# A change to a kernel

A Trainium2 kernel in Tile. Each change is traced through the code before it is run; then its result is given, and at the end why.

## The inputs

From the reference program:

~~~python
D_MODEL = 1024
BATCH = 1
SEQ = 256
DEPTH = 2
GRID_W = 64
NA_HEADS = 8
NA_HEAD_DIM = 64
NA_WIN_R = 8
NA_WIN_C = 16
NA_W = NA_HEADS * NA_HEAD_DIM
MLA_HEADS = 4
MLA_Q_RANK = 384
MLA_KV_RANK = 256
MLA_NOPE = 128
MLA_ROPE = 64
MLA_V = 128
MLA_QK = MLA_NOPE + MLA_ROPE
MLA_W = MLA_HEADS * MLA_V
GQA_HEADS = 8
GQA_KV_HEADS = 2
GQA_HEAD_DIM = 64
GQA_WINDOW = 128
GQA_Q_W = GQA_HEADS * GQA_HEAD_DIM
GQA_KV_W = GQA_KV_HEADS * GQA_HEAD_DIM
BLOCK = 128
N_BRANCH = 3
D_FF = 2816
CONV_W = 3
ROPE_THETA = 10000.0
EPS = 1e-6
NEG_INF = -1e30
IN_SPLITS = (3 * NA_W, MLA_Q_RANK, MLA_KV_RANK, MLA_ROPE, GQA_Q_W, 2 * GQA_KV_W, N_BRANCH * D_MODEL)
IN_W = 3 * NA_W + MLA_Q_RANK + MLA_KV_RANK + MLA_ROPE + GQA_Q_W + 2 * GQA_KV_W + N_BRANCH * D_MODEL
DEEPNORM_ALPHA = (2 * DEPTH) ** 0.25
DEEPNORM_BETA = (8 * DEPTH) ** -0.25
LN_EPS = 1e-5
ROPE_THETA_2 = 500000.0
ROPE_FRACTION = 4
RWKV_HEAD_DIM = 64
RWKV_DIM = D_MODEL // 2
RWKV_HEADS = RWKV_DIM // RWKV_HEAD_DIM
def setup_inputs(seed=0):
    out = dict(first_inputs(seed))
    for name, value in second_inputs(seed + 1).items():
        if name != "x":
            out[name + "_2"] = value
    return out
def setup_inputs(seed=0):
    import zlib
    import numpy as np
    out = dict(_drawn_inputs(seed))
    spreads = {}
    factors = {'b_gate': 8.0,
     'na_rpb': 3.345,
     'mla_qa_g': 8.0,
     'mla_kva_g': 6.646,
     'gqa_sink': 8.0,
     'ab_w_up_2': 8.0,
     'ab_a0_2': 8.0,
     'ab_k_k_2': 59.435,
     'ab_k_a_2': 23.604,
     'ab_lnx_g_2': 28.43,
     'ab_lnx_b_2': 26.437}
    for name, (base, spread) in spreads.items():
        noise = np.random.default_rng([zlib.crc32(name.encode()), seed]).standard_normal(out[name].shape)
        drawn = base * np.exp(spread * noise) if base else spread * noise
        out[name] = __import__('jax').numpy.asarray(drawn.astype(out[name].dtype))
    for name, factor in factors.items():
        out[name] = (out[name] * factor).astype(out[name].dtype)
    return out
~~~

## The kernel

This version passes the check below. Parts that the changes do not touch are left out, as marked.

~~~python
import itertools
import math
from contextlib import ExitStack
import numpy as np
import concourse.bass as bass
import concourse.tile as tile
from concourse import mybir
from concourse._compat import with_exitstack
F32 = mybir.dt.float32
F32R = mybir.dt.float32r
AF = mybir.ActivationFunctionType
OP = mybir.AluOpType
AX = mybir.AxisListType
PSUM = bass.MemoryType.PSUM
P = 128
T = 256
D = 1024
KT = D // P
NEG = -1e30
D_FF = 2816
IN_W = 6080
ALPHA = 4.0 ** 0.25
DECAY = math.exp(-0.5)
C_NAQ, C_NAK, C_NAV = 0, 512, 1024
C_CQ, C_KR = 1536, 2176
C_GQ, C_GKV, C_GATE = 2240, 2752, 3008
R_COLS = 1824
def _layout(parts):
    at, out = 0, {}
    for name, width in parts:
        out[name] = (at, width)
        at += width
    return out, at
CA, CA_W = _layout([("ident", 128), ("cos", 256), ("sin", 256), ("colmask", 64), ("band", 512)])
CB, CB_W = _layout([
# ... lines 36 to 39 left out
CB_RWKV, CB_DIL = CB["dil"][0], CB["cos2"][0]
def _const_a():
    a = np.zeros((P, CA_W), np.float32)
    def put(name, x):
        at, w = CA[name]
        a[:x.shape[0], at:at + w] = x.reshape(x.shape[0], w)
# ... lines 46 to 61 left out
def _const_b():
    a = np.zeros((P, CB_W), np.float32)
    f = np.float32
    def put(name, x):
        at, w = CB[name]
        a[:x.shape[0], at:at + w] = np.asarray(x, f).reshape(x.shape[0], w)
    def both(fn):
        q0 = np.arange(P)[:, None]
        m = [fn(q0, np.arange(P)[None, :]), fn(q0 + P, np.arange(T)[None, :])]
        return np.where(np.concatenate(m, 1), 0.0, NEG).astype(f)
    put("causal", both(lambda i, j: j <= i))
    put("dil", np.concatenate([
        both(lambda i, j: (j <= i) & (i - j <= 128)),
        both(lambda i, j: (j <= i) & ((i - j) % 4 == 0) & (i - j <= 512)),
        both(lambda i, j: (j <= i) & ((i - j) % 16 == 0) & (i - j <= 2048)),
    ], 1))
    s = np.arange(P)[:, None]
# ... lines 79 to 83 left out
    incl = u[:, None] <= u[None, :]
    two = lambda m: np.concatenate([m, m], 0)
    put("strict", -np.kron(np.eye(2), strict))
    put("incl", two(incl))
    def level(b):
        r, c = u[:, None], u[None, :]
        return (r // (2 * b) == c // (2 * b)) & (r % (2 * b) >= b) & (c % (2 * b) < b)
    put("levels", np.concatenate([np.kron(np.eye(2), level(b) + np.eye(64)) for b in (8, 16, 32)], 1))
    at = u[:, None] // 8 == u[None, :] // 8
    put("near", -two(strict & at).astype(f))
    put("eye8", np.arange(P)[:, None] % 8 == np.arange(8)[None, :])
    put("ones8", s // 8 == t // 8)
    half = 16
    inv = (f(500000.0) ** (-np.arange(half, dtype=f) / f(half))).astype(f)
    ang = np.arange(T, dtype=f)[:, None] * inv[None, :]
    cos, sin = np.cos(ang).astype(f).T, np.sin(ang).astype(f).T
    put("cos2", np.concatenate([cos, cos]))
    put("sin2", np.concatenate([-sin, sin]))
    return a
def _f(ap):
    return ap.bitcast(F32)
class Weights:
    def __init__(self, kt, n, parts):
        self.kt, self.n, self.parts = kt, n, parts
    def at(self, i, k, cols):
        return self.parts[k // self.n][i][:, k % self.n, cols]
class Core:
    def __init__(self, ctx, tc):
        self.tc, self.nc = tc, tc.nc
        e = ctx.enter_context
        self.cst = e(tc.tile_pool(name="cst", bufs=1))
        self.wp = e(tc.tile_pool(name="wp", bufs=3))
        self.act = e(tc.tile_pool(name="act", bufs=1))
        self.ps = e(tc.tile_pool(name="ps", bufs=1, space=PSUM))
        self.n_w = 0
    def lin(self, shape=(P, 2, T)):
        return self.ps.tile(list(shape), F32, name="lin", tag="lin", bufs=3)
    def bank(self, tag, shape, bufs=2):
        return self.ps.tile(list(shape), F32, name=tag, tag=tag, bufs=bufs)
    def weights(self, kt, cols, srcs):
        nc = self.nc
        raw = self.wp.tile([P, kt, cols], F32, name="raw", tag="raw", bufs=2)
        for dst, src in srcs:
            nc.sync.dma_start(dst(raw), src)
        n = max(1, 1024 // cols)
        parts = []
        for k0 in range(0, kt, n):
            m = min(n, kt - k0)
            src = raw[:, k0:k0 + m, :]
            hi = self.wp.tile([P, m, cols], F32R, name="whi", tag="whi", bufs=4)
            lo = self.wp.tile([P, m, cols], F32R, name="wlo", tag="wlo", bufs=4)
            nc.scalar.copy(hi, src)
            c = cols * m // 4 // 128 * 128
            s_, h_, l_ = (t.rearrange("p k c -> p (k c)") for t in (src, _f(hi), lo))
            if c:
                nc.gpsimd.tensor_tensor(l_[:, :c], s_[:, :c], h_[:, :c], op=OP.subtract)
            nc.vector.tensor_tensor(l_[:, c:], s_[:, c:], h_[:, c:], op=OP.subtract)
            parts.append((hi, lo))
        return Weights(kt, n, parts)
    def wcols(self, w, k0, kt, c0, cols):
        src = w[k0 * P:(k0 + kt) * P, c0:c0 + cols].rearrange("(k p) n -> p k n", p=P)
        return self.weights(kt, cols, [(lambda r: r, src)])
    def mm3(self, out, w, k, cols, x, xs, first, last, w_moves=False):
        for j, (a, b) in enumerate(((0, 0), (0, 1), (1, 0))):
            a_, b_ = w.at(a, k, cols), x[b][xs]
            if w_moves:
                a_, b_ = b_, a_
            self.nc.tensor.matmul(out, a_, b_, start=first and j == 0, stop=last and j == 2)
    def feat(self, out, w, col, x, k0=0, m=P):
        for k in range(w.kt):
            self.mm3(out, w, k, slice(col, col + m), x, (slice(None), k0 + k, slice(None)), k == 0, k == w.kt - 1)
    def tok(self, out, w, col, cols, x, t, k0=0, first=True, last=True):
        for k in range(w.kt):
            self.mm3(out, w, k, slice(col, col + cols), x, (slice(None), k0 + k, slice(t * P, (t + 1) * P)),
                     first and k == 0, last and k == w.kt - 1, True)
    def both(self, w, x):
        out = [self.bank("lin", (P, T), 3) for _ in range(2)]
        for k in range(w.kt):
            for f in range(2):
                self.mm3(out[f], w, k, slice(f * P, (f + 1) * P), x, (slice(None), k, slice(None)),
                         k == 0, k == w.kt - 1)
        return out
    def split(self, hi, lo, src):
        self.nc.scalar.copy(hi, src)
        self.nc.vector.tensor_tensor(lo, src, _f(hi), op=OP.subtract)
    def split_scaled(self, hi, lo, src, scale):
        nc = self.nc
        nc.scalar.activation(hi, src, AF.Copy, scale=scale)
        nc.vector.scalar_tensor_tensor(lo, src, scale, _f(hi), op0=OP.mult, op1=OP.subtract)
    def token_sums(self, tiles, w=1, sel=None):
        nc = self.nc
        p = self.bank("tr", (P, 2, w))
        sel = self.ones[:, 0:w] if sel is None else sel
        for t in range(2):
            for i, a in enumerate(tiles):
                nc.tensor.matmul(p[:, t, :], a[:, t * P:(t + 1) * P], sel, start=i == 0, stop=i == len(tiles) - 1)
        return p
    def rsqrt(self, sums, n, eps, w=1):
        nc = self.nc
        v = self.act.tile([P, 2, w], F32, name="var", tag="var", bufs=4)
        r = self.act.tile([P, 2, w], F32, name="rnat", tag="rnat", bufs=4)
        nc.vector.tensor_scalar(v, sums, 1.0 / n, eps, op0=OP.mult, op1=OP.add)
        nc.gpsimd.tensor_tensor(r, v, self.mhalf[:, None, 0:w].to_broadcast([P, 2, w]), op=OP.pow)
        return r
    def rows(self, c, name):
        nc = self.nc
        p = self.bank("tr", (P, T))
        for t in range(2):
            nc.tensor.transpose(p[:, t * P:(t + 1) * P], c[:, t, 0:1].to_broadcast([P, P]), self.ident)
        r = self.act.tile([P, T], F32, name=name, tag="rstd", bufs=3)
        nc.scalar.copy(r, p)
        return r
def bc(ap, n):
    return ap[:, None, :].to_broadcast([ap.shape[0], n, ap.shape[1]])
def back(ap):
    dims = [list(d) for d in ap.ap]
    step, n = dims[-1]
    return bass.AP(tensor=ap.tensor, offset=ap.offset + step * (n - 1), ap=dims[:-1] + [[-step, n]])
def cols_of(j):
    return slice(256 * j, 256 * j + 256)
def transpose(k, x, j):
    p = k.bank("tr", (P, 2, T))
    for t in range(2):
        for f in range(2):
            c = (2 * j + f) * P
            k.nc.tensor.transpose(p[:, f, t * P:(t + 1) * P], x[:, t, c:c + P], k.ident)
    return p
class Rms:
    def __init__(self, k, x, g):
        self.k, self.x, self.g = k, x, g
        self.hi = k.act.tile([P, KT, T], F32R, name="hh", tag="hh")
        self.lo = k.act.tile([P, KT, T], F32R, name="hl", tag="hl")
        self.ssq = k.act.tile([P, 2, 4], F32, name="ssq", tag="ssq", bufs=2)
    def feed(self, t, c, part=None):
        k, nc, x = self.k, self.k.nc, self.x
        j = c.start // 256
        xs = x[:, t, c]
        if part is not None:
            nc.vector.tensor_tensor(xs, part, xs, op=OP.add)
        sq = k.act.tile([P, 256], F32, name="sq", tag="sq", bufs=2)
        nc.scalar.activation(sq, xs, AF.Square, accum_out=self.ssq[:, t, j:j + 1])
        if t == 0:
            return
        p = transpose(k, x, j)
        for f in range(2):
            t = 2 * j + f
            k.split_scaled(self.hi[:, t, :], self.lo[:, t, :], p[:, f, :], self.g[:, t:t + 1])
    def end(self, eps=1e-6):
        k = self.k
        s = k.act.tile([P, 2, 1], F32, name="sums", tag="var", bufs=4)
        k.nc.vector.tensor_reduce(s, self.ssq[:, :, None, :], axis=AX.X, op=OP.add)
        self.rn = k.rsqrt(s, D, eps)
        self.r = k.rows(self.rn, "r")
        return self.r
def load_x(k, x):
    xt = k.act.tile([P, 2, D], F32, name="x", tag="x")
    for t in range(2):
        k.nc.sync.dma_start(xt[:, t, :], x[0, t * P:(t + 1) * P, :])
    return xt
def spread(k, v, b):
    k.nc.scalar.dma_start(b, bass.AP(tensor=v.tensor, offset=v.offset, ap=[[0, P], [1, D]]))
    return b
def columns(k, rows, name):
    nc = k.nc
    n = sum(r.shape[0] for r in rows)
    assert n <= P
    cols = k.cst.tile([P, n], F32, name=name)
    nat = k.act.tile([P, P], F32, name="vn", tag="vn", bufs=2)
    out, at = [], 0
    for r in rows:
        m = r.shape[0]
        nc.scalar.dma_start(nat[at:at + m, :], r)
        out.append(cols[:, at:at + m])
        at += m
    p = k.bank("tr", (P, P))
    nc.tensor.transpose(p[:, :n], nat[:n, :], k.ident[:n, :n])
    nc.vector.tensor_copy(cols, p[:, :n])
    return out
def rows_of(v):
    return v.rearrange("(n p) -> n p", p=P)
class First:
    def __init__(self, k, a):
        self.k, self.a = k, a
        self.cols = [{}, {}]
        self.cols[0]["norm1_g"], = columns(k, [rows_of(a["norm1_g"][0])], "cols0")
    def vectors(self):
        k, a = self.k, self.a
        nc = k.nc
        for l in range(2):
            d = self.cols[l]
            names = ["mla_qa_g", "mla_kva_g", "b_gate", "norm2_g", "conv_b"] + ["norm1_g"] * l
            d.update(zip(names, columns(k, [rows_of(a[n][l]) for n in names], f"cols{l}a")))
            w = columns(k, [rows_of(a["conv_w"][l, i]) for i in range(2)], f"cols{l}b")
            w += columns(k, [rows_of(a["conv_w"][l, 2])], f"cols{l}c")
            d["w0"], d["w1"], d["w2"] = w
            s = k.cst.tile([P, 8], F32, name=f"sink{l}")
            g = a["gqa_sink"]
            nc.scalar.dma_start(s, bass.AP(tensor=g.tensor, offset=g.offset + 8 * l, ap=[[0, P], [1, 8]]))
            ns = k.cst.tile([P, 8], F32, name=f"nsink{l}")
            nc.vector.tensor_scalar(ns, s, -1.0, None, op0=OP.mult)
            d["sink"], d["nsink"] = s, ns
    def evac(self, dst, ps, r, n=2, scale=None):
        nc = self.k.nc
        if scale is None:
            nc.vector.tensor_tensor(dst, ps, bc(r, n), op=OP.mult)
        else:
            nc.vector.scalar_tensor_tensor(dst, ps, scale, bc(r, n), op0=OP.mult, op1=OP.mult)
    def transposed(self, p_, rev=False):
        k, nc = self.k, self.k.nc
        tr = k.bank("tr", (P, 2, 2, P))
        for qt in range(2):
            for kt in range(2):
                nc.tensor.transpose(tr[:, kt, qt, :], p_[:, qt, kt * P:(kt + 1) * P], k.ident)
        pt = self.mp.tile([P, 2, 2, P], F32, name="pT", tag="pT", bufs=2)
        if rev:
            nc.scalar.copy(back(pt.rearrange("p k q t -> p k (q t)")), tr.rearrange("p k q t -> p k (q t)"))
        else:
            nc.scalar.copy(pt, tr)
        return pt
    def finish(self, y, wbr_rows=None):
        k, nc = self.k, self.k.nc
        yh = self.mp.tile([P, 4, T], F32R, name="yh", tag="yh", bufs=2)
        yl = self.mp.tile([P, 4, T], F32R, name="yl", tag="yl", bufs=2)
        for qt in range(2):
            tr = k.bank("tr", (P, 4, P))
            for f in range(4):
                nc.tensor.transpose(tr[:, f, :], y[:, qt, f * P:(f + 1) * P], k.ident)
            k.split(yh[:, :, qt * P:(qt + 1) * P], yl[:, :, qt * P:(qt + 1) * P], tr)
        return yh, yl
    def normalise(self, y, pv, qt, h0, n, d, extra=None):
        nc = self.k.nc
        rec = self.mp.tile([P, n], F32, name="rec", tag="rec", bufs=4)
        if extra is None:
            nc.vector.reciprocal(rec, pv[:, :, d])
        else:
            den = self.mp.tile([P, n], F32, name="den", tag="den", bufs=4)
            nc.vector.tensor_tensor(den, pv[:, :, d], extra, op=OP.add)
            nc.vector.reciprocal(rec, den)
        nc.vector.tensor_tensor(
            y[:, qt, h0 * d:(h0 + n) * d].rearrange("p (h d) -> p h d", d=d), pv[:, :, :d],
            rec[:, :, None].to_broadcast([P, n, d]), op=OP.mult)
    def rope(self, i0, n):
        k, nc = self.k, self.k.nc
        rin, sw = self.rin, self.rsw
        for a, b in ((0, 32), (32, 0), (64, 96), (96, 64)):
            nc.sync.dma_start(sw[a:a + 32, i0:i0 + n, :], rin[b:b + 32, i0:i0 + n, :])
        x, s = rin[:, i0:i0 + n, :], sw[:, i0:i0 + n, :]
        nc.gpsimd.tensor_tensor(x, x, bc(k.cos, n), op=OP.mult)
        nc.vector.tensor_tensor(s, s, bc(k.sin, n), op=OP.mult)
        nc.vector.tensor_tensor(x, x, s, op=OP.add)
    def small_rms(self, c, n, w):
        k, nc = self.k, self.k.nc
        sq = self.big((n, T), "csq")
        nc.scalar.activation(sq, c, AF.Square)
        rn = k.rsqrt(k.token_sums([sq[:, i, :] for i in range(n)]), w, 1e-6)
        return k.rows(rn, "rc"), rn
    def mixer(self, l, x, rms, then=None):
        k, nc, a, d = self.k, self.k.nc, self.a, self.cols[l]
        w_in = a["w_in"][l]
        with k.tc.tile_pool(name=f"mix{l}", bufs=1) as mp:
            self.mp = mp
            def big(shape, name, dt=F32):
                return mp.tile([P] + list(shape), dt, name=name, tag="big", bufs=8)
# ... lines 347 to 352 left out
            for i in range(3):
                c0 = C_CQ + 256 * i
                if i < 2:
                    w = k.wcols(w_in, 0, KT, c0, 256)
                else:
                    def src(c, n):
                        return w_in[:, c:c + n].rearrange("(k p) n -> p k n", p=P)
                    w = k.weights(KT, 256, [(lambda t: t[:, :, :192], src(c0, 192)),
                                            (lambda t: t[:, :, 192:], src(C_KR, 64))])
                ps = k.lin()
                k.feat(ps[:, 0, :], w, 0, h)
                k.feat(ps[:, 1, :], w, P, h)
                if r is None:
                    r = rms.end()
                    rn = rms.rn
                    if then:
                        then()
                if i < 2:
                    self.evac(ct[:, 2 * i:2 * i + 2, :], ps, r)
                else:
                    self.evac(ct[:, 4:5, :], ps[:, 0:1, :], r, 1)
                    self.evac(self.rin[:, 2:3, :], ps[:, 1:2, :], r, 1)
            chi = big((5, T), "chi", F32R)
            clo = big((5, T), "clo", F32R)
            for i in range(5):
                g = d["mla_qa_g"][:, i:i + 1] if i < 3 else d["mla_kva_g"][:, i - 3:i - 2]
                k.split_scaled(chi[:, i, :], clo[:, i, :], ct[:, i, :], g)
            rq, _ = self.small_rms(ct[:, 0:3, :], 3, 384)
# ... lines 381 to 385 left out
            vm = mp.tile([P, 2, 4, 129], F32, name="vm")
            nc.gpsimd.memset(vm[:, :, :, 128:129], 1.0)
            cq, ck = (chi[:, 0:3, :], clo[:, 0:3, :]), (chi[:, 3:5, :], clo[:, 3:5, :])
            def heads(src, kt, c0, n):
                return k.weights(kt, 4 * n, [
                    (lambda t, i=i: t[:, i, :].rearrange("p (h c) -> p h c", c=n), src[:, i, :, c0:c0 + n])
                    for i in range(kt)])
            w = heads(wuq, 3, 128, 64)
# ... lines 394 to 416 left out
            for i in range(2):
                srcs = []
                for half in range(2):
                    src = w_in[:, C_GQ + half * 256 + i * 128:C_GQ + half * 256 + i * 128 + 128]
                    srcs.append((half, src))
                w = k.weights(KT, 256, [
                    (lambda t, half=half, j=j: t[:, :, j * 128 + half * 64:j * 128 + half * 64 + 64],
                     src[:, j * 64:(j + 1) * 64].rearrange("(k p) n -> p k n", p=P))
                    for half, src in srcs for j in range(2)])
                ps = k.lin()
                for f in range(2):
# ... lines 428 to 431 left out
            vg = mp.tile([P, 2, 2, 65], F32, name="vg")
            nc.gpsimd.memset(vg[:, :, :, 64:65], 1.0)
            gk = mp.tile([P, 2, P], F32, name="gk")
# ... lines 435 to 445 left out
            y = mp.tile([P, 2, 512], F32, name="y_nat", tag="y_nat", bufs=1)
            sc_ = 192.0 ** -0.5
            for hp in range(2):
                pts = []
                for hh in range(2):
                    hd = 2 * hp + hh
                    rows = slice((hd % 2) * 64, (hd % 2) * 64 + 64)
                    s = k.bank("sc", (P, 2, T))
                    for qt in range(2):
                        q = slice(qt * P, (qt + 1) * P)
                        nc.tensor.matmul(s[:, qt, :], qn[:, hd, q], kn[:, hd, :], start=True, stop=False)
                        nc.tensor.matmul(s[:, qt, :], self.rin[rows, hd // 2, q], self.rin[rows, 2, :],
                                         start=False, stop=True)
                    mx = mp.tile([P, 2], F32, name="mx", tag="mx", bufs=4)
                    nm = mp.tile([P, 2], F32, name="nm", tag="nm", bufs=4)
                    nc.vector.tensor_reduce(mx, s, axis=AX.X, op=OP.max)
                    nc.vector.tensor_scalar(nm, mx, -sc_, None, op0=OP.mult)
                    pr = mp.tile([P, 2, T], F32, name="pr", tag="pr", bufs=3)
# ... lines 464 to 476 left out
            vn = mp.tile([P, 2, 8, 65], F32, name="vn_")
            nc.gpsimd.memset(vn[:, :, :, 64:65], 1.0)
            for dst, c0, sc in ((nq, C_NAQ, 0.125), (nk, C_NAK, None)):
                for j in range(2):
                    w = k.wcols(w_in, 0, KT, c0 + j * 256, 256)
                    ps = k.lin()
                    for f in range(2):
                        k.feat(ps[:, f, :], w, f * P, h)
                    o = dst[:, 2 * j:2 * j + 2, :]
                    self.evac(back(o) if dst is nq else o, ps, r, 2, sc)
            for j in range(2):
                w = k.wcols(w_in, 0, KT, C_NAV + j * 256, 256)
# ... lines 489 to 495 left out
            y = mp.tile([P, 2, 512], F32, name="y_nat", tag="y_nat", bufs=1)
            for kv in range(2):
                rows = slice(kv * 64, kv * 64 + 64)
                nm = mp.tile([P, 2, 4], F32, name="nmg", tag="nmg", bufs=2)
                pvs = None
                pts = []
                for j in range(4):
# ... lines 503 to 507 left out
                    pr = mp.tile([P, 2, T], F32, name="pr", tag="pr", bufs=3)
# ... lines 509 to 515 left out
                    pt = self.transposed(pr)
                    if pvs is None:
                        pvs = [k.bank("pv", (P, 4, 65), 1), k.bank("lin", (P, 4, 65), 3)]
                    for qt in range(2):
# ... lines 520 to 522 left out
                es = mp.tile([P, 2, 4], F32, name="es", tag="es", bufs=2)
# ... lines 524 to 533 left out
            for hg in range(2):
                nab = big((4, 6, 64), "nab")
                for odd in range(2):
                    for j in range(4):
                        src = bass.AP(tensor=rpb.tensor,
                                      offset=rpb.offset + l * 3720 + (hg * 4 + j) * 465 + (4 + odd) * 31 - 48,
                                      ap=[[1, 64], [31, 6], [1, 64]])
                        nc.sync.dma_start(nab[odd * 64:odd * 64 + 64, j, :, :], src)
                nabf = nab.rearrange("p h r c -> p (h r) c")
                nc.gpsimd.tensor_tensor(nabf, nabf, k.colmask[:, None, :].to_broadcast([P, 24, 64]), op=OP.add)
                nabs.append(nab)
            y = mp.tile([P, 2, 512], F32, name="y_nat", tag="y_nat", bufs=1)
            for hg in range(2):
                pvs = None
                for j in range(4):
                    hd = 4 * hg + j
                    rows = slice((hd % 2) * 64, (hd % 2) * 64 + 64)
                    s = k.bank("sc", (P, 2, T))
                    for qt in range(2):
                        nc.tensor.matmul(s[:, qt, :], nq[rows, hd // 2, qt * P:(qt + 1) * P],
                                         nk[rows, hd // 2, :], start=True, stop=True)
                    pr = mp.tile([P, 2, T], F32, name="pr", tag="pr", bufs=3)
                    nm = mp.tile([P, 2], F32, name="nm", tag="nm", bufs=4)
# ... lines 557 to 563 left out
                    pt = self.transposed(pr, True)
                    if pvs is None:
                        pvs = [k.bank("pv", (P, 4, 65), 1), k.bank("lin", (P, 4, 65), 3)]
                    for qt in range(2):
# ... lines 568 to 577 left out
            for j in range(4):
# ... lines 579 to 582 left out
                for t in range(2):
                    nxt.feed(t, cols_of(j), ps[:, t, :])
        return nxt
    def branch(self, l, b, h, r, y, m, first=False, last=False):
# ... lines 587 to 605 left out
        for i in range(2):
            w = k.wcols(w_br, 0, 4, i * 512, 512)
            for j in range(2):
                ps = k.lin()
                for f in range(2):
                    k.feat(ps[:, f, :], w, (2 * j + f) * P, y)
                t = slice(4 * i + 2 * j, 4 * i + 2 * j + 2)
                if first:
                    nc.vector.tensor_tensor(m[:, t, :], ps, g[:, t, :], op=OP.mult)
                else:
                    nc.vector.tensor_tensor(g[:, t, :], ps, g[:, t, :], op=OP.mult)
                    nc.gpsimd.tensor_tensor(m[:, t, :], m[:, t, :], g[:, t, :], op=OP.add)
# ... lines 618 to 621 left out
    def ffn(self, l, x, rms, next_g):
# ... lines 623 to 625 left out
        NF = D_FF // P
        r = None
        with k.tc.tile_pool(name=f"ffn{l}", bufs=1) as fp:
            ah = fp.tile([P, NF, T], F32R, name="ah")
            al = fp.tile([P, NF, T], F32R, name="al")
            us = [fp.tile([P, 2, T + 2], F32, name=f"u{i}") for i in range(4)]
# ... lines 632 to 634 left out
            for j in range(NF // 2):
                cs = []
                for s in range(2):
                    w = k.wcols(w_up, 0, KT, s * D_FF + j * 256, 256)
                    ps = k.lin()
                    for f in range(2):
                        k.feat(ps[:, f, :], w, f * P, h)
                    if r is None:
                        r = rms.end()
                    u = us[(2 * j + s) % 4]
                    self.evac(u[:, :, 1:T + 1], ps, r)
                    c = fp.tile([P, 2, T], F32, name="c", tag="c", bufs=4)
                    for f in range(2):
                        i = s * NF + 2 * j + f
                        nc.scalar.activation(c[:, f, :], u[:, f, 1:T + 1], AF.Identity,
                                             bias=d["conv_b"][:, i:i + 1], scale=d["w1"][:, i:i + 1])
                        nc.vector.scalar_tensor_tensor(c[:, f, :], u[:, f, 0:T], d["w0"][:, i:i + 1], c[:, f, :],
                                                       op0=OP.mult, op1=OP.add)
                        nc.vector.scalar_tensor_tensor(c[:, f, :], u[:, f, 2:T + 2], d["w2"][:, i:i + 1],
                                                       c[:, f, :], op0=OP.mult, op1=OP.add)
                    cs.append(c)
                nc.scalar.activation(cs[1], cs[1], AF.Gelu_apprx_tanh)
                nc.gpsimd.tensor_tensor(cs[0], cs[0], cs[1], op=OP.mult)
                k.split(ah[:, 2 * j:2 * j + 2, :], al[:, 2 * j:2 * j + 2, :], cs[0])
            nxt = Rms(k, x, next_g)
            self.down(k, w_down, NF, (ah, al), nxt.feed)
        return nxt
    @staticmethod
    def down(k, w, nk, act, feed):
        chunks = [(k0, min(8, nk - k0)) for k0 in range(0, nk, 8)]
        for j in range(4):
            ps = [k.bank("sc", (P, 256)), k.bank("lin", (P, 256), 3)]
            ahead = 2 if j == 3 else 1
            groups = [[c] for c in chunks[:-ahead]] + [chunks[-ahead:]]
            for group in groups:
                ws = [k.wcols(w, k0, kt, j * 256, 256) for k0, kt in group]
                for t in range(2):
                    for (k0, kt), wt in zip(group, ws):
                        k.tok(ps[t], wt, 0, 256, act, t, k0, first=k0 == 0, last=k0 + kt == nk)
                    if group is groups[-1]:
                        feed(t, cols_of(j), ps[t])
def setup(k, a):
    nc = k.nc
    ca = k.cst.tile([P, CA_W], F32, name="ca")
    nc.scalar.dma_start(ca[:, 0:P], a["const_a"][:, 0:P])
    k.rest = lambda: nc.scalar.dma_start(ca[:, P:], a["const_a"][:, P:])
    get = lambda n: ca[:, CA[n][0]:CA[n][0] + CA[n][1]]
    k.ident, k.cos, k.sin, k.colmask, k.band = (get(n) for n in ("ident", "cos", "sin", "colmask", "band"))
    k.ones = k.cst.tile([P, P], F32, name="ones")
    nc.gpsimd.memset(k.ones, 1.0)
    k.mhalf = k.cst.tile([P, 8], F32, name="mhalf")
    nc.gpsimd.memset(k.mhalf, -0.5)
class Norm:
    def __init__(self, k, x, g, b, out=None):
        self.k, self.x, self.g, self.b, self.out = k, x, g, b, out
        self.st = [[], []]
        self.alpha = ALPHA
        self.h = None
    def feed(self, t, c, part):
        k, nc = self.k, self.k.nc
        xs = self.x[:, t, c]
        nc.vector.scalar_tensor_tensor(xs, xs, self.alpha, part, op0=OP.mult, op1=OP.add)
        n = c.stop - c.start
        if not self.st[t]:
            self.st[t] = [k.act.tile([P, D // n, 6], F32, name="bst", tag="bst", bufs=2), 0]
        st, i = self.st[t]
        nc.vector.bn_stats(st[:, i, :], xs)
        self.st[t][1] += 1
        if c.stop == D:
            self.end(t)
    def end(self, t):
        k, nc = self.k, self.k.nc
        v = k.act.tile([P, 4], F32, name="mv", tag="mv", bufs=4)
        mu, rn = v[:, 0:1], v[:, 2:3]
        nc.vector.bn_aggr(v[:, 0:2], self.st[t][0])
        nc.vector.tensor_scalar(rn, v[:, 1:2], 1e-5, None, op0=OP.add)
        nc.gpsimd.tensor_tensor(rn, rn, k.mhalf[:, 0:1], op=OP.pow)
        nc.vector.scalar_tensor_tensor(v[:, 3:4], mu, -1.0, rn, op0=OP.mult, op1=OP.mult)
        if self.out is None and self.h is None:
            self.h = [k.act.tile([P, KT, T], F32R, name=n, tag=n) for n in ("hh", "hl")]
        tok = slice(t * P, (t + 1) * P)
        for j in range(4):
            c = cols_of(j)
            xs = self.x[:, t, c]
            if j == 3:
                nc.scalar.activation(xs, xs, AF.Identity, scale=rn, bias=v[:, 3:4])
                nc.gpsimd.tensor_tensor(xs, xs, self.g[:, c], op=OP.mult)
                nc.gpsimd.tensor_tensor(xs, xs, self.b[:, c], op=OP.add)
            else:
                nc.vector.scalar_tensor_tensor(xs, xs, mu, self.g[:, c], op0=OP.subtract, op1=OP.mult)
                nc.vector.scalar_tensor_tensor(xs, xs, rn, self.b[:, c], op0=OP.mult, op1=OP.add)
            if self.out is not None:
                nc.sync.dma_start(self.out[0, tok, c], xs)
                continue
            p = k.bank(("tr", "sc")[j % 2], (P, 2, P))
            for f in range(2):
                nc.tensor.transpose(p[:, f, :], xs[:, f * P:(f + 1) * P], k.ident)
            fs = slice(2 * j, 2 * j + 2)
            k.split(self.h[0][:, fs, tok], self.h[1][:, fs, tok], p)
class Second:
    def __init__(self, k, a):
        self.k, self.a = k, a
        nc = k.nc
        mix = a["ab_shift_mix_2"][0]
        vs = [("mix", mix[:1792].rearrange("(n p) -> n p", p=P)), ("a0", rows_of(a["ab_a0_2"][0])),
              ("kk", rows_of(a["ab_k_k_2"][0])), ("ka", rows_of(a["ab_k_a_2"][0])),
              ("rk", a["ab_r_k_2"][0].rearrange("(n h) d -> n (h d)", h=2)),
              ("lg", rows_of(a["ab_lnx_g_2"][0])), ("lb", rows_of(a["ab_lnx_b_2"][0]))]
        vs.append(("final", rows_of(a["final_g"])))
        self.c = dict(zip([n for n, _ in vs], columns(k, [v for _, v in vs], "cols2")))
        m2 = k.cst.tile([P, 1], F32, name="mix2")
        nc.scalar.dma_start(m2[0:32, :], mix[1792:1824].rearrange("(p o) -> p o", o=1))
        om = k.cst.tile([P, 16], F32, name="om")
        nc.vector.tensor_scalar(om[:, 0:14], self.c["mix"], -1.0, 1.0, op0=OP.mult, op1=OP.add)
        nc.vector.tensor_scalar(om[0:32, 14:15], m2[0:32, :], -1.0, 1.0, op0=OP.mult, op1=OP.add)
        ika = k.cst.tile([P, 4], F32, name="ika")
        nc.vector.tensor_scalar(ika, self.c["ka"], -1.0, 1.0, op0=OP.mult, op1=OP.add)
        self.c["om"], self.c["mix2"], self.c["ika"] = om, m2, ika
    def consts(self, pool, c0, c1):
        k, nc = self.k, self.k.nc
        cb = pool.tile([P, c1 - c0], F32, name="cb")
        nc.scalar.dma_start(cb, self.a["const_b"][:, c0:c1])
        self.b = {n: cb[:, s - c0:s - c0 + w] for n, (s, w) in CB.items() if s >= c0 and s + w <= c1}
    def rotary(self, x, n):
        k, nc = self.k, self.k.nc
        sw = self.mp.tile([32, n, T], F32, name="rsw", tag="rsw", bufs=self.rot_bufs)
        nc.sync.dma_start(sw[0:16], x[16:32, :, :])
        nc.sync.dma_start(sw[16:32], x[0:16, :, :])
        x = x[0:32, :, :]
        nc.gpsimd.tensor_tensor(x, x, bc(self.b["cos2"][0:32], n), op=OP.mult)
        nc.gpsimd.tensor_tensor(sw, sw, bc(self.b["sin2"][0:32], n), op=OP.mult)
        nc.vector.tensor_tensor(x, x, sw, op=OP.add)
    def causal_pv(self, p, pv, v, tag="tr"):
        k, nc = self.k, self.k.nc
        tr = k.bank(tag, (P, 3, P), 3 if tag == "lin" else 2)
        for i in range(3):
            nc.tensor.transpose(tr[:, i, :], p[:, i * P:(i + 1) * P], k.ident)
        pt = self.mp.tile([P, 3, P], F32, name="pT", tag="pT", bufs=2)
        nc.scalar.copy(pt, tr)
        nc.tensor.matmul(pv[0], pt[:, 0, :], v(0), start=True, stop=True)
        for kt in range(2):
            nc.tensor.matmul(pv[1], pt[:, 1 + kt, :], v(kt), start=kt == 0, stop=kt == 1)
    def normalise(self, y, pv):
        nc, n = self.k.nc, y.shape[1]
        rec = self.mp.tile([P, n], F32, name="rec", tag="rec", bufs=4)
        nc.vector.reciprocal(rec, pv[:, :, 128])
        nc.vector.tensor_tensor(y, pv[:, :, :128], rec[:, :, None].to_broadcast([P, n, 128]), op=OP.mult)
    def to_feat(self, y, yh, yl, n, tag="tr"):
        k, nc = self.k, self.k.nc
        for qt in range(2):
            tr = k.bank(tag, (P, n, P), 3 if tag == "lin" else 2)
            for f in range(n):
                nc.tensor.transpose(tr[:, f, :], y[:, qt, f, :], k.ident)
            k.split(yh[:, :, qt * P:(qt + 1) * P], yl[:, :, qt * P:(qt + 1) * P], tr)
    def rwkv_moba(self, x, rms):
# ... lines 790 to 795 left out
        def r4(name, shape=(4, T), dt=F32):
            return mp.tile([P] + list(shape), dt, name=name, tag="r4", bufs=10)
        wa = r4("wa", (2, 512))
        wup, aup = wa[:, 0, :], wa[:, 1, :]
        nc.sync.dma_start(wup[0:64, :], a["ab_w_up_2"][0])
        nc.sync.dma_start(wup[64:65, :], a["ab_w0_2"][0:1, :])
        nc.sync.dma_start(aup[64:128, :], a["ab_a_up_2"][0])
        zs = [mp.tile([P, 2, T + 1], F32, name=f"z{i}", tag="z", bufs=2) for i in range(2)]
        for z in zs:
            nc.gpsimd.memset(z[:, :, 0:1], 0.0)
        st = {"n": 0, "r": None}
        def project(c0, cols, dsts):
            w = k.wcols(w_in, 0, KT, c0, cols)
            ps = k.lin()
            for f, (dst, m, mix, om) in enumerate(dsts):
                k.feat(ps[0:m, f, :], w, f * P, h, m=m)
            if st["r"] is None:
                st["r"] = rms.end()
            r = st["r"]
# ... lines 815 to 818 left out
            nc.vector.tensor_tensor(z[0:m, 0:n, 1:T + 1], ps[0:m, 0:n, :], bc(r[0:m, :], n), op=OP.mult)
            for f, (dst, m, mix, om) in enumerate(dsts):
                nc.scalar.activation(dst, z[0:m, f, 1:T + 1], AF.Copy, scale=om)
                nc.vector.scalar_tensor_tensor(dst, z[0:m, f, 0:T], mix, dst, op0=OP.mult, op1=OP.add)
        zl = r4("zl")
        col = lambda t, i, m=P: t[0:m, i:i + 1]
        mix, om = c["mix"], c["om"]
        project(1536, 256, [(zl[:, 0, :], P, col(mix, 12), col(om, 12)), (zl[:, 1, :], P, col(mix, 13), col(om, 13))])
        project(1792, 32, [(zl[0:32, 2, :], 32, col(c["mix2"], 0, 32), col(om, 14, 32))])
        def heads(q, name):
            t = r4(name)
            for j in range(2):
                i = 4 * q + 2 * j
                project(i * P, 256, [(t[:, 2 * j + f, :], P, col(mix, i + f), col(om, i + f)) for f in range(2)])
            return t
        K, R = heads(1, "k4"), heads(0, "r4_")
# ... lines 835 to 842 left out
        A = r4("a4")
# ... lines 844 to 856 left out
        for j in range(2):
# ... lines 858 to 865 left out
            nc.scalar.activation(pi[:, 2 * j:2 * j + 2, :], p, AF.Exp, scale=DECAY)
        ch = lambda t: t.rearrange("p f (c t) -> p f c t", t=64)
        sel = b["bones"][:, 0:128:64]
        def head_rows(n, tag="tr"):
# ... lines 870 to 881 left out
        def head_sums(x4):
            p = k.bank("tr", (P, 2, 8))
            for t in range(2):
                for i in range(4):
                    nc.tensor.matmul(p[:, t, 2 * i:2 * i + 2], x4[:, i, t * P:(t + 1) * P], sel, start=True, stop=True)
            return p
        KK = r4("kk")
        for i in range(4):
            nc.scalar.activation(KK[:, i, :], K[:, i, :], AF.Copy, scale=c["kk"][:, i:i + 1])
        sq = r4("kksq")
        nc.scalar.activation(sq, KK, AF.Square)
        p = head_sums(sq)
        n1 = mp.tile([P, 2, 8], F32, name="n1")
        n2 = mp.tile([P, 2, 8], F32, name="n2")
        nc.vector.tensor_scalar(n1, p, 1e-24, None, op0=OP.max)
        nc.gpsimd.tensor_tensor(n2, n1, k.mhalf[:, None, :].to_broadcast([P, 2, 8]), op=OP.pow)
        for j, p in head_rows(n2):
            nc.vector.tensor_tensor(KK[:, 2 * j:2 * j + 2, :], KK[:, 2 * j:2 * j + 2, :], p, op=OP.mult)
        halves = [(slice(hf * 64, hf * 64 + 64),) * 2 for hf in range(2)]
        def r8(name, shape=(4, 4, 128)):
            return mp.tile([P] + list(shape), F32, name=name, tag="r8", bufs=7)
        def by_pair(p, w, v):
            for i in range(4):
                nc.tensor.matmul(p[:, i, :], w(i), v(i), start=True, stop=True)
            return p
        AR = mp.tile([P, 4, 4, 2, 64], F32, name="ar", tag="r8", bufs=7)
        AQ, RQ = AR[:, :, :, 0, :], AR[:, :, :, 1, :]
        nc.vector.tensor_tensor(AQ, ch(KK), pp[:, :, :, 0:64], op=OP.mult)
        AP_ = r4("ap")
        nc.gpsimd.tensor_tensor(AP_, A, pi, op=OP.mult)
        def off_zero(t):
            for rw, hc in halves:
                nc.gpsimd.memset(t[rw, :, :, 64 - hc.start:128 - hc.start], 0.0)
            return t
        def natural(x8, name):
            n = r8(name)
            for i in range(4):
                p = k.bank("tr", (P, 4, P))
                for cc in range(4):
                    nc.tensor.transpose(p[:, cc, :], x8[:, i, cc, :], ident)
                (nc.scalar.copy if i % 2 else nc.vector.tensor_copy)(n[:, i], p)
            return n
        strict = b["strict"].rearrange("p (h s) -> p h s", s=64)
        m64 = lambda m, n: m[:, None, :].to_broadcast([P, n, 64])
        def scores(x8, name, also=None):
            l0, l1 = r8(name), r4(name + "1", (4, 4, 64))
# ... lines 928 to 942 left out
        small = mp.tile([P, 16, 8], F32, name="small", tag="s8", bufs=1)
        def pick(cc, p):
            nc.vector.tensor_tensor(near[:, cc], p, m64(b["near"], 4), op=OP.mult)
            nc.vector.tensor_reduce(small[:, 4 * cc:4 * cc + 4], near[:, cc].rearrange("p f (b t) -> p f t b", t=8),
                                    axis=AX.X, op=OP.add)
        Bb = off_zero(r8("bb"))
        for rw, hc in halves:
            nc.vector.tensor_tensor(Bb[rw, :, :, hc], ch(AP_)[rw], ch(KK)[rw], op=OP.mult)
        nc.gpsimd.tensor_tensor(RQ, ch(R), pp[:, :, :, 1:65], op=OP.mult)
# ... lines 952 to 961 left out
        inv8 = mp.tile([P, 16, 8], F32, name="inv8", tag="s8", bufs=1)
# ... lines 963 to 974 left out
        Kb = off_zero(r8("kb"))
        for rw, hc in halves:
            nc.vector.tensor_tensor(Kb[rw, :, :, hc], ch(K)[rw], ch(pi)[rw], op=OP.mult)
        for i in range(4):
# ... lines 979 to 1003 left out
        V = heads(2, "v4")
        Tm = r8("tm")
        Z = k.act.tile([P, 4, 4, 128], F32, name="zm", tag="hh")
        Tb = r8("tb")
        def by_chunk(tag, w, v, bufs=2):
            p = k.bank(tag, (P, 4, 128), bufs)
            for i in range(4):
                nc.tensor.matmul(p[:, i, :], w[:, i, :], v[:, i, :], start=True, stop=True)
            return p
        def begin(cc):
            blocks = lambda t: t.rearrange("p f (b t) -> p f b t", t=8)
            nc.vector.tensor_tensor(
                blocks(Tb[:, cc]), inv8[:, 4 * cc:4 * cc + 4, None, :].to_broadcast([P, 4, 16, 8]),
                b["ones8"].rearrange("p (b t) -> p b t", t=8)[:, None].to_broadcast([P, 4, 16, 8]), op=OP.mult)
            p = k.bank("tr", (P, 4, 128))
            for i in range(4):
                nc.tensor.transpose(p[:, i, :], Tb[:, cc, i, :], ident)
            nc.scalar.copy(Tm[:, cc], p)
        def step(lv, cc):
            p = by_chunk("lin", LB0[:, cc], Tm[:, cc], 3)
            nc.vector.tensor_tensor(Z[:, cc], p, b["levels"][:, None, lv * 128:(lv + 1) * 128].to_broadcast([P, 4, 128]),
                                    op=OP.mult)
            if lv < 2:
                p = by_chunk("tr", Tb[:, cc], Z[:, cc])
                nc.scalar.copy(Tm[:, cc], p)
            p = by_chunk("sc", Z[:, cc], Tb[:, cc])
            (nc.vector.tensor_copy if cc % 2 else nc.scalar.copy)(Tb[:, cc], p)
        Bn = natural(Bb, "bn8")
        LK0, LK1 = scores(Kb, "lk")
        Kn = natural(Kb, "kn8")
        Vb = off_zero(r8("vb8"))
        for t in range(2):
# ... lines 1036 to 1038 left out
            m = mp.tile([P, 8], F32, name="vm", tag="yv", bufs=4)
            nc.vector.tensor_reduce(m, p.rearrange("p f (h d) -> p (f h) d", d=64), axis=AX.X, op=OP.add)
            nc.vector.tensor_scalar(m, m, 1.0 / 64, None, op0=OP.mult)
            for c2 in range(2):
                src = slice(c2 * 64, c2 * 64 + 64)
                for hf, (rw, hc) in enumerate(halves):
                    nc.vector.tensor_tensor(Vb[rw, 2 * t + c2, :, hc], p[src, :, hc],
                                            m[src, hf::2, None].to_broadcast([64, 4, 64]), op=OP.subtract)
        S0, X0, Y = r8("s0"), r8("x0"), r4("y4", (2, 4, 128))
        for cc in range(4):
            if cc < 3:
                p = by_pair(k.bank("sc", (P, 4, 128)), lambda i: Kn[:, i, cc, :], lambda i: Vb[:, cc, i, :])
                nc.scalar.copy(S0[:, cc], p)
            p = by_pair(k.bank("tr", (P, 4, 128)), lambda i: LK0[:, cc, i, :], lambda i: Vb[:, cc, i, :])
            nc.vector.tensor_copy(X0[:, cc], p)
            if cc % 2 == 0:
                py = k.bank("lin", (P, 4, 128), 3)
            by_pair(py[cc % 2 * 64:cc % 2 * 64 + 64], lambda i: LK1[:, cc, i, :], lambda i: Vb[:, cc, i, :])
            if cc % 2:
                nc.scalar.copy(Y[:, cc // 2], py)
        gup = r4("gup", (2, 512))
        nc.sync.dma_start(gup[:, 0, :], a["ab_g_up_2"][0, 0:128, :])
        nc.sync.dma_start(gup[0:32, 1, :], a["ab_g_up_2"][0, 128:160, :])
        G = r4("g4")
        for j in range(2):
# ... lines 1064 to 1069 left out
        for j in range(2):
            p = k.bank("sc", (P, 2, T))
            t = slice(2 * j, 2 * j + 2)
            nc.tensor.matmul(p, b["bones"], R[:, t, :], start=True, stop=True)
            nc.vector.tensor_tensor(V[:, t, :], V[:, t, :], p, op=OP.mult)
# ... lines 1075 to 1080 left out
        for lv in range(3):
            for cc in range(4):
                step(lv, cc)
        last = lambda rw, n: pp[rw, :, 0:3, 64:65].to_broadcast([n, 4, 3, 64])
        Ab = off_zero(r8("ab8"))
        for rw, hc in halves:
            nc.vector.tensor_tensor(Ab[rw, :, 1:4, hc], AQ[rw, :, 1:4, :], last(rw, 64), op=OP.mult)
        nc.gpsimd.tensor_tensor(RQ[:, :, 1:4, :], RQ[:, :, 1:4, :], last(slice(0, P), P), op=OP.mult)
        def scan(cc, S):
            xs = X0[:, cc]
            if S is not None:
                p = by_pair(k.bank("sc", (P, 4, 128)), lambda i: Ab[:, i, cc, :], lambda i: S[:, i, :])
                nc.vector.tensor_tensor(xs, xs, p, op=OP.subtract)
            p = by_pair(k.bank("sc", (P, 4, 128)), lambda i: Tb[:, cc, i, :], lambda i: xs[:, i, :])
            u = mp.tile([P, 4, 128], F32, name="u_", tag="z", bufs=2)
            nc.vector.tensor_copy(u, p)
            nS = None
            if cc < 3:
                nS = S0[:, cc]
                if S is not None:
                    d = mp.tile([P, 4, 128], F32, name="d_", tag="z", bufs=2)
                    nc.gpsimd.tensor_tensor(d, S, pp[:, :, cc - 1, 64:65].to_broadcast([P, 4, 128]), op=OP.mult)
                    nc.gpsimd.tensor_tensor(nS, nS, d, op=OP.add)
                p = by_pair(k.bank("sc", (P, 4, 128)), lambda i: Bn[:, i, cc, :], lambda i: u[:, i, :])
                nc.vector.tensor_tensor(nS, nS, p, op=OP.add)
            rw = slice(cc % 2 * 64, cc % 2 * 64 + 64)
# ... lines 1107 to 1113 left out
        yh = k.act.tile([P, KT, T], F32R, name="yh", tag="hh")
        yl = k.act.tile([P, KT, T], F32R, name="yl", tag="hl")
        def head_norm(t):
            y = Y[:, t].rearrange("p f (h d) -> p (f h) d", d=64)
            v = mp.tile([P, 8], F32, name="yv", tag="yv", bufs=4)
            e = mp.tile([P, 8, 64], F32, name="ye", tag="ye", bufs=1)
# ... lines 1120 to 1133 left out
        S = None
        for cc in range(4):
            S = scan(cc, S)
# ... lines 1137 to 1141 left out
        for hp in range(2):
            pvs = [k.bank("pv", (P, 2, 129), 1), k.bank("lin", (P, 2, 129), 3)]
            for hh in range(2):
# ... lines 1145 to 1149 left out
                pr = mp.tile([P, 384], F32, name="pr", tag="pr", bufs=2)
                nm = mp.tile([P, 2], F32, name="nm", tag="nm", bufs=4)
# ... lines 1152 to 1169 left out
    def out_part(self, x, w_out, y, norm, k0, kt):
        k, nc = self.k, self.k.nc
        for j in range(4):
            w = k.wcols(w_out, k0, kt, j * 256, 256)
            ps = k.lin()
            for t in range(2):
                k.tok(ps[:, t, :], w, 0, 256, y, t, k0)
            xs = x[:, :, cols_of(j)]
            nc.vector.scalar_tensor_tensor(xs, xs, ALPHA, ps, op0=OP.mult, op1=OP.add)
            yield
        norm.alpha = 1.0
    def out_proj(self, w_out, y, norm, k0, kt):
        k = self.k
        cols = 8 * 256 // kt
        ws = [k.wcols(w_out, k0, kt, c, cols) for c in range(0, D, cols)]
        for t in range(2):
            for c in range(0, D, 512):
                ps = k.lin((P, 512))
                k.tok(ps, ws[c // cols], c % cols, 512, y, t, k0)
                norm.feed(t, slice(c, c + 512), ps)
    def dilated(self, x, h):
# ... lines 1191 to 1194 left out
        yh = mp.tile([P, 8, T], F32R, name="yh")
        yl = mp.tile([P, 8, T], F32R, name="yl")
        sc_ = 128.0 ** -0.5
        def project(hp, got):
            qs = mp.tile([P, 4, 2, T], F32, name="qs", tag="qs", bufs=3)
            vb = mp.tile([P, 2, 2, 129], F32, name="vb", tag="vb", bufs=3)
# ... lines 1201 to 1220 left out
        def attend(hp, qs, vb):
            prs = []
            for hh in range(2):
                pr = mp.tile([P, 3, 384], F32, name="pr", tag="pr", bufs=2)
                nm = mp.tile([P, 2, 3], F32, name="nm", tag="nm", bufs=4)
# ... lines 1226 to 1245 left out
            y = mp.tile([P, 2, 2, 128], F32, name="y", tag="y", bufs=2)
# ... lines 1247 to 1264 left out
    def mlp(self, l, x, h, out=None):
        k, nc, a = self.k, self.k.nc, self.a
        w1, w2 = a["mlp_w1_2"][l], a["mlp_w2_2"][l]
        with k.tc.tile_pool(name=f"mlp{l}", bufs=1) as self.mp:
            mp = self.mp
            norm = self.norm(x, "ln2", l, out)
            ah = mp.tile([P, 32, T], F32R, name="ah")
            al = mp.tile([P, 32, T], F32R, name="al")
            for j in range(16):
                w = k.wcols(w1, 0, KT, j * 256, 256)
                r = mp.tile([P, 2, T], F32, name="r_", tag="r_", bufs=2)
# ... lines 1276 to 1287 left out
    def norm(self, x, name, l, out=None, tile_of=None):
        if tile_of is None:
            def tile_of(n):
                return self.mp.tile([P, D], F32, name=n)
        gb = [spread(self.k, self.a[f"{name}_{n}_2"][l], tile_of(n + "_")) for n in "gb"]
        return Norm(self.k, x, *gb, out)
    def run(self, x, rms, out):
        k = self.k
        with k.tc.tile_pool(name="rwkv", bufs=1) as self.mp:
            self.consts(self.mp, 0, CB_RWKV)
            h = self.rwkv_moba(x, rms).h
        h = self.mlp(0, x, h)
        with k.tc.tile_pool(name="dil", bufs=1) as self.mp:
            self.consts(self.mp, CB_DIL, CB_W)
            h = self.dilated(x, h).h
        self.mlp(1, x, h, out)
# ... lines 1304 to 1313 left out
    def then():
        k.rest()
        f.vectors()
# ... lines 1317 to 1322 left out
_INS = ["x", "norm1_g", "w_in", "b_gate", "na_rpb", "mla_qa_g", "mla_kva_g", "mla_w_uq", "mla_w_ukv", "gqa_sink",
# ... lines 1324 to 1327 left out
def kernel(**inputs):
# ... lines 1329 to 1335 left out
    a = {n[3:]: nc.dram_tensor(n, v.shape, mybir.dt.from_np(v.dtype), kind="ExternalInput").ap()
         for n, v in arrays.items()}
    out = nc.dram_tensor("out_0", (1, T, D), F32, kind="ExternalOutput").ap()
# ... lines 1339 to 1343 left out
~~~

## The check

Each version is built for the chip and then run in the instruction-level simulator with its race detector on. The run must end, and the outputs must be finite and agree with the reference within bounds. A version can fail by a data race, a semaphore race, a deadlock, NaN or inf, wrong values, a read of memory that it has not written, or a refusal by the build. The simulator fills memory that was never written with NaN and refuses most reads of bytes that still belong to an earlier tile. Tile gives a tile its slot at its first write; tiles of one tag take their slots in the order in which the code first writes them, while other ready work may be reordered; a deadlock over slots is found when the kernel is built.

## Change 1, to the kernel above

~~~diff
--- before.py
+++ after.py
@@ -124,7 +124,10 @@
         nc = self.nc
         raw = self.wp.tile([P, kt, cols], F32, name="raw", tag="raw", bufs=2)
         for dst, src in srcs:
-            nc.sync.dma_start(dst(raw), src)
+            halves = [slice(0, kt)] if self.n_w else [slice(0, kt // 2), slice(kt // 2, kt)]
+            for s in halves:
+                nc.sync.dma_start(dst(raw)[:, s], src[:, s])
+        self.n_w += 1
         n = max(1, 1024 // cols)
         parts = []
         for k0 in range(0, kt, n):
@@ -221,7 +224,10 @@
         if part is not None:
             nc.vector.tensor_tensor(xs, part, xs, op=OP.add)
         sq = k.act.tile([P, 256], F32, name="sq", tag="sq", bufs=2)
-        nc.scalar.activation(sq, xs, AF.Square, accum_out=self.ssq[:, t, j:j + 1])
+        if part is None:
+            nc.vector.tensor_tensor_reduce(sq, xs, xs, 1.0, 0.0, OP.mult, OP.add, self.ssq[:, t, j:j + 1])
+        else:
+            nc.scalar.activation(sq, xs, AF.Square, accum_out=self.ssq[:, t, j:j + 1])
         if t == 0:
             return
         p = transpose(k, x, j)
@@ -237,8 +243,8 @@
         return self.r
 def load_x(k, x):
     xt = k.act.tile([P, 2, D], F32, name="x", tag="x")
-    for t in range(2):
-        k.nc.sync.dma_start(xt[:, t, :], x[0, t * P:(t + 1) * P, :])
+    for j in range(4):
+        k.nc.sync.dma_start(xt[:, :, cols_of(j)], x[0, :, cols_of(j)].rearrange("(t p) n -> p t n", p=P))
     return xt
 def spread(k, v, b):
     k.nc.scalar.dma_start(b, bass.AP(tensor=v.tensor, offset=v.offset, ap=[[0, P], [1, D]]))
@@ -684,6 +690,8 @@
     nc.gpsimd.memset(k.ones, 1.0)
     k.mhalf = k.cst.tile([P, 8], F32, name="mhalf")
     nc.gpsimd.memset(k.mhalf, -0.5)
+    table = k.cst.tile([P, 8], F32, name="table")
+    nc.scalar.activation(table, k.mhalf, AF.Square)
 class Norm:
     def __init__(self, k, x, g, b, out=None):
         self.k, self.x, self.g, self.b, self.out = k, x, g, b, out
~~~

### Trace

1. The hunks, in order.
   - `Core.weights`: each source DMA becomes a loop over `halves`. Both sides are sliced on their dim 1 with `s`, and `self.n_w` is counted. This touches tag `raw` (bufs=2) and the SP queue.
   - `Rms.feed`: when `part is None`, the square and its sum move from ScalarE to a VectorE `tensor_tensor_reduce`. This touches `sq` and `ssq[:, t, j:j+1]`.
   - `load_x`: two row-block DMAs become four column-block DMAs into `xt[:, :, cols_of(j)]`.
   - `setup`: adds a tile `table` [P, 8] in `cst` and one Square activation reading `k.mhalf`.

2. `load_x`. For j=0 the destination is `xt[:, :, 0:256]`, shape [128, 2, 256]. The source is `x[0, :, 0:256].rearrange("(t p) n -> p t n", p=P)`, and 256 rows give t=2, so its shape is also [128, 2, 256]. Row t*128+p lands at partition p, block t, which is where the old code put it. The blocks j=0..3 cover columns 0 to 1023, so all of `xt` is written. The last dim is contiguous and the partition dim comes first on the SBUF side. Each reader `x[:, t, c]` with c = `cols_of(j)` depends on exactly one of the DMAs, and Tile derives that wait. This is a clean rewrite.

3. `setup`. Does the activation read bytes before they are written? `nc.gpsimd.memset(k.mhalf, -0.5)` stands two lines above and fills all 8 columns, and Tile orders the read after it. The output `table` is F32 [P, 8] in SBUF, 32 bytes of data per partition before padding. Nothing reads it, so it only brings a table load forward. Square is a function the kernel already uses.

4. `Rms.feed`. With `part is None`, `tensor_tensor_reduce(sq, xs, xs, 1.0, 0.0, OP.mult, OP.add, self.ssq[:, t, j:j + 1])` multiplies xs by itself and adds along 256 columns into one [P, 1] column. All operands are F32 in SBUF. Both inputs are the same tile from partition 0, so the Trainium skill's hazard of two VectorE inputs starting in different quadrants does not arise. Start 0.0 with add gives the sum of squares. `ssq` is [P, 2, 4], and t=0..1 with j=0..3 fills all eight columns before `end` reduces it. The positional order of the builder's arguments cannot be confirmed from the printed lines. It reads as out, two inputs, scale, scalar, two ops, accumulator, and no printed line contradicts that.

5. `weights`, ordinary callers. `wcols` passes a source rearranged to "p k n" and `lambda r: r`, so dim 1 on both sides is k. If the first call has kt=8, then `n_w` is 0 and `halves` is [0:4, 4:8]. The two DMAs cover k = 0..7. On later calls `halves` is [0:kt], the whole dim. In the mixer's i == 2 case, `t[:, :, :192]` and `src(c0, 192)` also keep k as dim 1 with size 8. The GQA sources `t[:, :, j * 128 + ...]` and their "p k n" sources do the same. All of these load completely. `self.n_w` is set to 0 in `__init__`, so the name exists before its first read.

6. `weights`, the caller `heads` in `mixer`. Is dim 1 k here too? The lines are:
   `(lambda t, i=i: t[:, i, :].rearrange("p (h c) -> p h c", c=n), src[:, i, :, c0:c0 + n])`, for i in range(kt), with `k.weights(kt, 4 * n, ...)`.
   The k index is already fixed by `i`. What comes back is [P, h, c], so dim 1 is the head. The row has 4*n columns and is split by c=n, which gives h=4.

7. Numbers for `w = heads(wuq, 3, 128, 64)`: kt=3, cols=256, `raw` is [128, 3, 256]. Earlier `wcols` calls in this mixer have already run, so `n_w` is above 0 and `halves` = [slice(0, 3)].
   - i=0: `dst(raw)` is `raw[:, 0, :]` as [128, 4, 64]. `[:, 0:3]` leaves heads 0, 1, 2, which is columns 0..191. The source is cut the same way, so the shapes match and the build has no shape complaint here.
   - i=1: columns 0..191 of `raw[:, 1, :]`.
   - i=2 (last): columns 0..191 of `raw[:, 2, :]`.
   Columns 192..255 of every k, head 3's 64 weights, get no DMA. Before the change the whole [128, 4, 64] view was transferred.

8. Does anything else write those columns before a read? `raw` is written only by the DMA loop in `weights`. Next, n = max(1, 1024 // 256) = 4, k0=0, m = min(4, 3) = 3, and `src = raw[:, 0:3, :]`. `nc.scalar.copy(hi, src)` reads all 768 columns, and the subtracts read the same `src`. So the copy reads 3 × 64 F32 columns that this tile never had written.

9. What those bytes hold: tag `raw` has two slots. The three `wcols`/`weights` calls for i=0..2 each filled an 8×256 tile, 8 KiB per partition, before this call. The new tile takes a reused slot, so columns 192..255 of each k still hold an earlier w_in tile's data. The simulator refuses most reads of bytes that still belong to an earlier tile, this copy's among them, so the run stops at the copy rather than carrying on with stale finite weights or NaN.

10. Could the lines left out in `mixer` (394 to 416) avoid it? The call `heads(wuq, 3, 128, 64)` and the helper are both printed, and the copy is inside the printed `weights`, so no unseen line stands between the DMAs and the read. Any call with kt=2 there would lose two of four heads by the same slice. A kt of 4 would have escaped, but 3 does not.

11. Weighing. `load_x` and the table activation hold up, and the VectorE reduction looks right apart from an argument order that cannot be checked. The slice in `weights` assumes dim 1 is k, which `heads` breaks at its first use with kt=3, on every schedule. The forecast is a refused read of bytes in `raw` that this tile did not write and that belong to an earlier tile. A build refusal of the new reduction is the smaller alternative.

Verdict before the run: it reads memory that it has not written, or goes out of bounds (chance of passing: 3 in 100).

### Result

The version read memory that it had not written, or went out of bounds.

~~~text
RuntimeError: Attempt to read data for sbuf tensor raw_452 (id: 74) accessed memory that's potentially conflicting with
  - raw_277 (line 125, id: 52)
~~~

## Trying a fix

Steps 6 to 9 of the trace found this: `raw_452` is the `raw` tile whose columns 192 to 255 no DMA wrote, and `raw_277` (line 125) is an earlier tile of that slot. A repair must transfer each source's whole view on every call after the first.

~~~diff
--- before.py
+++ after.py
@@ -125,5 +125,5 @@
         raw = self.wp.tile([P, kt, cols], F32, name="raw", tag="raw", bufs=2)
         for dst, src in srcs:
-            halves = [slice(0, kt)] if self.n_w else [slice(0, kt // 2), slice(kt // 2, kt)]
+            halves = [slice(None)] if self.n_w else [slice(0, kt // 2), slice(kt // 2, kt)]
             for s in halves:
                 nc.sync.dma_start(dst(raw)[:, s], src[:, s])
~~~

With `slice(None)` each later call moves the whole view, so `heads` fills all four heads of every k. Only the first call is halved; the first printed calls all go through `wcols` or sources with k as dim 1 of size 8, so 0:4 and 4:8 cover it. What the refused read may hide is the new `tensor_tensor_reduce`, whose argument order is unconfirmed, and the two slots of `ssq`. The reduction was built already, so a pass is likely. Chance of passing: 87 in 100.

The patched version passed the check.

The run confirms that whole views after the first call clear the refusal; the patched version was not run on a chip. The patch cures the fault and keeps the halved first load, the reduction and the column blocks; no run tested these alone. `slice(None)` moves more than `slice(0, kt)` only where a view's dim 1 is longer than `kt`, so the pass ties the refusal to such a view. The message names no call, so that `raw_452` belongs to the first `heads` call is likely, not shown. The first call still slices `dst(raw)` on dim 1, which would break if `heads` came first. Lines 347 to 352 of `mixer` are left out, so that the first call has k as dim 1 rests on the printed calls and on the pass.

## Why change 1 failed

The deciding rule, that most reads of bytes of an earlier tile are refused, this copy's among them, is the checker's, and the message shows it for this read. Before the change `nc.sync.dma_start(dst(raw), src)` moved each whole view, so what dim 1 meant did not matter. A chip would be harmed too by the code alone: head 3's weights are never loaded, so stale numbers enter the product (not run).

The trace in hindsight. Steps 6 to 9 decided it. Recounted, 3 rows times 64 columns are missing, as step 8 says.

Step 9's earlier owner is borne out by the message, though not which call made it.

Step 4's argument order stayed a guess about the builder. The patched version keeps that call and passed, which settles it for the check.

To carry over. When a shared helper starts slicing a view that its callers build, work out what that dim is for every caller, and compare the elements loaded with those the next instruction reads.
